# A change to a kernel

A Trainium2 kernel in raw Bass. Each change is traced through the code before it is run; then its result is given, and at the end why.

## The inputs

From the reference program:

~~~python
D_MODEL = 1024
BATCH = 1
SEQ = 1024
DEPTH = 1
HEAD_DIM = 64
N_Q_HEADS = 8
N_KV_HEADS = 2
Q_PER_KV = N_Q_HEADS // N_KV_HEADS
ATTN_WIDTH = N_Q_HEADS * HEAD_DIM
KV_WIDTH = N_KV_HEADS * HEAD_DIM
WINDOW = 128
ATTN_BLOCK = WINDOW
CONV_WIDTH = D_MODEL // 2
CONV_KERNEL = 31
MIX_WIDTH = ATTN_WIDTH + CONV_WIDTH
IN_WIDTH = ATTN_WIDTH + 2 * KV_WIDTH + 2 * CONV_WIDTH
N_EXPERTS = 32
TOP_K = 4
D_EXPERT = D_MODEL
SWIGLU_LIMIT = 7.0
SWIGLU_ALPHA = 1.702
EXPERT_BLOCK = 128
RMS_EPS = 1e-5
LN_EPS = 1e-5
kernel_name = "hymba_conformer_swa_sink_moe"
_drawn_inputs = setup_inputs
def setup_inputs(seed: int = 0) -> dict:
    key = jax.random.key(seed)
    ks = jax.random.split(key, 24)
    f32 = jnp.float32
    def nrm(k, shape, scale):
        return jax.random.normal(k, shape, f32) * scale
    L = DEPTH
    return {
        "x": nrm(ks[0], (BATCH, SEQ, D_MODEL), 1.0),
        "g_mix": 1.0 + nrm(ks[1], (L, D_MODEL), 0.02),
        "w_in": nrm(ks[2], (L, D_MODEL, IN_WIDTH), D_MODEL ** -0.5),
        "b_in": nrm(ks[3], (L, IN_WIDTH), 0.02),
        "sinks": nrm(ks[4], (L, N_Q_HEADS), 0.5),
        "w_dw": nrm(ks[5], (L, CONV_KERNEL, CONV_WIDTH), CONV_KERNEL ** -0.5),
        "b_dw": nrm(ks[6], (L, CONV_WIDTH), 0.02),
        "ln_g": 1.0 + nrm(ks[7], (L, CONV_WIDTH), 0.02),
        "ln_b": nrm(ks[8], (L, CONV_WIDTH), 0.02),
        "g_attn_out": 1.0 + nrm(ks[9], (L, ATTN_WIDTH), 0.02),
        "g_conv_out": 1.0 + nrm(ks[10], (L, CONV_WIDTH), 0.02),
        "w_out": nrm(ks[11], (L, MIX_WIDTH, D_MODEL), MIX_WIDTH ** -0.5),
        "b_out": nrm(ks[12], (L, D_MODEL), 0.02),
        "g_ffn": 1.0 + nrm(ks[13], (L, D_MODEL), 0.02),
        "w_router": nrm(ks[14], (L, D_MODEL, N_EXPERTS), D_MODEL ** -0.5),
        "b_router": nrm(ks[15], (L, N_EXPERTS), 0.01),
        "w1": nrm(ks[16], (L, N_EXPERTS, D_MODEL, 2 * D_EXPERT), D_MODEL ** -0.5),
        "b1": nrm(ks[17], (L, N_EXPERTS, 2 * D_EXPERT), 0.02),
        "w2": nrm(ks[18], (L, N_EXPERTS, D_EXPERT, D_MODEL), D_EXPERT ** -0.5),
        "b2": nrm(ks[19], (L, N_EXPERTS, D_MODEL), 0.02),
        "g_final": 1.0 + nrm(ks[20], (D_MODEL,), 0.02),
    }
def setup_inputs(seed=0):
    import zlib
    import numpy as np
    out = dict(_drawn_inputs(seed))
    spreads = {}
    factors = {'sinks': 4.76, 'b_router': 2.713, 'b1': 6.849, 'b2': 7.955, 'g_final': 2.95}
    for name, (base, spread) in spreads.items():
        noise = np.random.default_rng([zlib.crc32(name.encode()), seed]).standard_normal(out[name].shape)
        drawn = base * np.exp(spread * noise) if base else spread * noise
        out[name] = __import__('jax').numpy.asarray(drawn.astype(out[name].dtype))
    for name, factor in factors.items():
        out[name] = (out[name] * factor).astype(out[name].dtype)
    return out
~~~

## The kernel

This version passes the check below. Parts that the changes do not touch are left out, as marked.

~~~python
import concourse.bass as bass
from concourse import mybir
from contextlib import ExitStack
F32 = mybir.dt.float32
F16 = mybir.dt.float16
BF16 = mybir.dt.bfloat16
U32 = mybir.dt.uint32
I32 = mybir.dt.int32
ALU = mybir.AluOpType
ACT = mybir.ActivationFunctionType
AXX = mybir.AxisListType.X
P = 128
SEQ = 1024
D = 1024
T = SEQ // P
KC = D // P
# ... lines 17 to 19 left out
CT = CW // P
TAPS = 31
NE, TOPK = 32, 4
HALF = 512
UNIT = KC * HALF
KV_UNIT = KC * 256
RING = 3
MIX_UNITS = 6
W1_UNITS, W2_UNITS = 4, 2
ITEM_UNITS = W1_UNITS + W2_UNITS
ITEM_ROWS = 256
WIDTHS = (64, 96, 128, 160, 192, 224, 256)
ITEMS = NE + SEQ * TOPK // ITEM_ROWS
# ... lines 33 to 38 stand in the diff
W_SCALE, X_SCALE = 64.0, 16.0
Z_SCALE = W_SCALE * X_SCALE
LIMIT, ALPHA = 7.0, 1.702
EPS = 1e-5
SCORE_SCALE = HD ** -0.5
OUT_SCALE = X_SCALE * D ** 0.5
PARAMS = {}
_at = 0
for _name, _n in (("b_gate", CT), ("b_a", CT), ("b_q", GROUP), ("b_k", 1), ("w_dw", CT * TAPS), ("b_dw", CT),
                  ("ln_g", CT), ("ln_b", CT), ("g_attn", CT), ("g_conv", CT), ("sinks", HEADS)):
    PARAMS[_name] = (_at, _at + _n)
    _at += _n
N_PARAMS = _at
# ... lines 52 to 59 left out
def hymba_layer_kernel(nc, x, w_units, w_kv, params, rows, b_v, b_router, w_router, b1, b2, consts, table0, zeros, out):
    h_rows = nc.dram_tensor("h_rows", (SEQ + SPARE, D), F32, kind="Internal").ap()
    y_rows = nc.dram_tensor("y_rows", (SEQ + SPARE, D), F32, kind="Internal").ap()
    table = nc.dram_tensor("slot_table", (NE * SEQ, 2), U32, kind="Internal").ap()
    ctx = ExitStack()
    with ctx:
        def sem(name):
            return ctx.enter_context(nc.semaphore(name))
# ... lines 68 to 70 left out
        KB = 256
        arena = ctx.enter_context(nc.sbuf_tensor("arena", [P, 111 * KB + 192], F32))
        ps = ctx.enter_context(nc.psum_tensor("ps", [P, 8, HALF], F32))
        def view(word, shape, dt=F32):
            n = 1
            for s in shape:
                n *= s
            words = n * (4 if dt in (F32, U32, I32) else 2) // 4
            v = arena[:, int(word):int(word) + words]
            if dt != F32:
                v = v.bitcast(dt)
            if len(shape) == 2:
                v = v.rearrange("p (a b) -> p a b", a=shape[0])
            if len(shape) == 3:
                v = v.rearrange("p (a b c) -> p a b c", a=shape[0], b=shape[1])
            return v
        A, B, C, DD, G, E, K = 0, 32 * KB, 56 * KB, 65 * KB, 81 * KB, 93 * KB, 101 * KB
        u_hi = view(A, (KC, SEQ), F16)
        u_lo = view(A + 16 * KB, (KC, SEQ), F16)
        q_t = view(B, (GROUP, SEQ))
        k_t = view(B + 16 * KB, (SEQ,))
        v_sb = view(B + 20 * KB, (T, P))
        cu = [view(C, (TAPS - 1 + SEQ,)), view(C + TAPS - 1 + SEQ, (TAPS - 1 + SEQ,)),
              view(G, (TAPS - 1 + SEQ,)), view(G + TAPS - 1 + SEQ, (TAPS - 1 + SEQ,))]
        conv = view(DD, (CT, SEQ))
        tap_part = view(G + 2 * (TAPS - 1 + SEQ), (2, SEQ - DVE_TOKENS))
        x_in = view(G, (2, D))
        xn = view(G + 8 * KB, (D,))
        g_mix = view(E, (D,))
        band_f = view(E + 4 * KB, (2 * P,))
        sg = view(E, (2, HALF))
        mix_hi = view(A, (2 * CT, SEQ), F16)
        mix_lo = view(A + 16 * KB, (2 * CT, SEQ), F16)
        prob = view(G, (2, GROUP, 2 * P))
# ... lines 105 to 112 stand in the diff
        ht_lo = view(G + 10 * KB, (KC, P), F16)
        b2_sb = view(E, (D,))
        wr = view(E + 4 * KB, (KC * NE,))
        wr_hi = view(E + 5 * KB, (KC, NE), F16)
        wr_lo = view(E + 5.5 * KB, (KC, NE), F16)
        xg = view(A, (2, D))
        xt_hi = view(A + 8 * KB, (KC, ITEM_ROWS), F16)
        xt_lo = view(A + 12 * KB, (KC, ITEM_ROWS), F16)
        act_hi = view(A + 16 * KB, (KC, ITEM_ROWS), F16)
        act_lo = view(A + 20 * KB, (KC, ITEM_ROWS), F16)
        y_sb = view(A + 24 * KB, (2, D))
        b1_sb = view(C, (2 * KC, NE))
        g_top = view(C + 2 * KB, (KC, NE))
# ... lines 126 to 129 left out
        glu = view(DD, (2, ITEM_ROWS))
        lin = view(DD + 2 * KB, (2, ITEM_ROWS))
        sig = view(DD + 4 * KB, (2, ITEM_ROWS))
        gs = view(DD + 6 * KB, (2, ITEM_ROWS))
        act = view(DD + 8 * KB, (2, ITEM_ROWS))
        idx_all = view(DD + 10 * KB, (ITEMS, 2, 2), U32)
        idx_g = view(DD + 11 * KB, (2, 2), U32)
        idx_s = view(DD + 11 * KB + 4, (2, 2), U32)
        fin = view(B, (6, D))
        g_final = view(G, (D,))
# ... lines 140 to 160 left out
        rs = small((2, HALF))
        neg_sinks = small((HEADS,))
        ss1, rs1, ss2, rs2, ss3, rs3 = (small((T,)) for _ in range(6))
# ... lines 164 to 179 left out
        slots = view(DD + 13 * KB, (T, TOPK), U32)
        pay = view(DD + 13 * KB + 32, (T, TOPK * 2), U32)
        mb = view(DD + 13 * KB + 96, (T, NE), BF16)
        gt_sb = view(E + 7.5 * KB, (P,))
        cnt, xe, st, en = (small((1,)) for _ in range(4))
        itm = view(DD + 14 * KB, (4, ITEMS))
        mt, rr, t1 = (view(DD + 15 * KB + 64 * i, (EXTRA,)) for i in range(3))
        items = view(DD + 12 * KB, (4, ITEMS), I32)
        W_LAST = 3 * ITEMS
        raw_full = [sem(f"raw_full{s}") for s in range(RING)]
        hi_done, lo_dve, lo_pool, raw_scaled = sem("hi_done"), sem("lo_dve"), sem("lo_pool"), sem("raw_scaled_pool")
        c_in, g_in, xin = sem("consts_loaded"), sem("g_mix_loaded"), [sem("x_loaded0"), sem("x_loaded1")]
        step_pool, step_dve = sem("waits_passed_pool"), sem("waits_passed_dve")
        setup, eps_p = sem("setup_pool"), sem("eps_added")
        setup_d = sem("setup_dve")
        x_sq, x_rs, x_nd, x_tr, u_hd, u_ld = (sem(n) for n in ("x_squared", "x_rstd", "x_normed", "x_transposed", "u_hi_done", "u_lo_done"))
        proj, ev_a, ev_d = sem("proj_done"), sem("proj_read_act"), sem("proj_read_dve")
        tap_d, tap_p, tap_m = sem("taps_dve"), sem("taps_pool"), sem("tap_products_pool")
        mean_pe, sub_d, vsq_a, var_pe, ve_d, root_a, rstd_d = (sem(n) for n in ("mean_done", "centred", "centred_squared", "var_done", "var_copied", "root_done", "rstd_done"))
        y_d, sgm_a, z_p, s_d, csq_a, ms_pe, mse_d, m_d, mhi_a, mlo_p = (sem(n) for n in (
            "ln_scaled", "swish_sigmoid", "ln_affine", "swish_done", "branch_squared", "meansq_done", "meansq_copied", "branch_normed", "mix_hi_done", "mix_lo_done"))
        sc_pe, mx_d, nm_d, dsk_d, exp_a, den_d, rden_d, pn_p, pt_pe, pta, ptd, ot_pe, og_a = (sem(n) for n in (
# ... lines 202 to 208 stand in the diff
        init = sem("tables_initialised")
        cnt_pe, it_d, st_pe, row_pe, items_ready = (sem(n) for n in ("counts_done", "item_step", "starts_done", "item_rows_done", "items_ready"))
        b1_in, b1_t, idx_in, lists_ready, clr = sem("b1_loaded"), sem("b1_tables"), sem("lists_loaded"), sem("lists_ready"), sem("expert_cleared")
        used, xt_ready, xt_hd, t_done = (sem(n) for n in ("units_used", "xt_ready", "xt_hi_done", "rows_transposed"))
        ig, is_, xg_in = sem("idx_gather"), sem("idx_scatter"), [sem("rows_gathered0"), sem("rows_gathered1")]
        dch, sig_a, ahi_a, yd, ysc = sem("dve_expert_step"), sem("sigmoid_done"), sem("act_hi_done"), sem("y_done"), [sem("y_scattered0"), sem("y_scattered1")]
        f_in = [sem(f"final_loaded{i}") for i in range(6)]
        gf_in, f_sq, f_rs, f_d, f_st = (sem(n) for n in ("g_final_loaded", "final_squared", "final_rstd", "final_done", "final_stored"))
        block = ctx.enter_context(nc.Block())
        def unit_cols(u):
            return KV_UNIT if u == 3 else UNIT
        def proj_reader(n):
            if n < 16:
                c, r = n // 4, n % 4
                return (ev_a, 2 * c + r + 1) if r < 2 else (ev_d, 2 * c + r - 1)
            return (ev_a, 8 + n - 15) if n < 26 else (ev_d, 8 + n - 25)
        def wait_mix_unit_used(e, u):
            e.wait_ge(*((proj, (8, 16, 24, 28)[u]) if u < 4 else (out_pe, 2 * T)))
# ... lines 227 to 238 left out
        def split_lo(e, slot, a, b, done):
            e.scalar_tensor_tensor(out=wlo[:, slot, a:b], in0=raw[:, slot, a:b], scalar=W_SCALE,
                                   in1=whi[:, slot, a:b], op0=ALU.mult, op1=ALU.subtract).then_inc(done, 1)
        def mixer_split(e, u):
            slot, n = u % RING, unit_cols(u)
            if u >= RING:
                wait_mix_unit_used(e, u - RING)
            if e is act_engine[0]:
                e.wait_ge(raw_full[slot], 16 * (u // RING + 1))
                split_hi(e, u, slot, n)
            else:
                e.wait_ge(hi_done, u + 1)
                cut = DVE_SPLIT * n // UNIT
                if e is dve_engine[0]:
                    split_lo(e, slot, 0, cut, lo_dve)
                else:
                    split_lo_pool(e, u + 1, slot, cut, n)
        act_engine, dve_engine, pool_engine = [None], [None], [None]
        def after_waits(e):
            e.sem_inc(step_pool if e is pool_engine[0] else step_dve, 1)
        def item_hi(e, i, v):
            e.wait_ge(used, i * ITEM_UNITS + (v - 2))
            e.wait_ge(raw_full[v % RING], i * 32 + 16 * (3 + v // RING))
            split_hi(e, v, v % RING, UNIT)
        def item_lo_dve(e, i, v):
            e.wait_ge(hi_done, i * ITEM_UNITS + (MIX_UNITS + v + 1))
            split_lo(e, v % RING, 0, DVE_SPLIT, lo_dve)
        def item_lo_pool(e, i, v):
            e.wait_ge(hi_done, i * ITEM_UNITS + (MIX_UNITS + v + 1))
            after_waits(e)
            split_lo_pool(e, i * ITEM_UNITS + (MIX_UNITS + v + 1), v % RING, DVE_SPLIT, UNIT)
        DCH0 = 8
        CLIPPED, MADE, SPLIT = (4, 11, 19, 27), (7, 15, 23, 31), (12, 20, 28, 32)
        items_flat = items.rearrange("p a b -> p (a b)")
        N_CONST_DMAS = 16 * 5
        @block.sync
        def _(e):
# ... lines 276 to 296 left out
            e.dma_start(h_rows[SEQ:SEQ + SPARE, :], zeros).then_inc(init, 16)
            e.dma_start(y_rows[SEQ:SEQ + SPARE, :], zeros).then_inc(init, 16)
            for u in range(3, 8):
                load_unit(u)
            e.wait_ge(ot_pe, 2 * T)
            e.wait_ge(ms_pe, 4)
            e.dma_start(b_out, rows[1]).then_inc(r_in, 16)
            e.dma_start(g_ffn, rows[2]).then_inc(r_in, 16)
            e.dma_start(b2_sb[0:NE, :], b2).then_inc(r_in, 16)
            e.dma_start(wr, w_router).then_inc(r_in, 16)
            e.wait_ge(mhi_a, 4 * CT)
            e.wait_ge(mlo_p, 4 * CT)
            e.dma_start(b1_sb.rearrange("p a b -> p (a b)"), b1).then_inc(b1_in, 16)
            def first_item(v):
# ... lines 311 to 321 stand in the diff
                if t == T:
                    first_item(2)
# ... lines 324 to 330 stand in the diff
                        e.wait_ge(s, i * ITEM_UNITS + (MIX_UNITS + v - 2))
                    src = w_units[bass.ds(expert * ITEM_UNITS + (MIX_UNITS - 1 + v), 1)].rearrange("a p n -> p (a n)")
                    e.dma_start(raw[:, v % RING, :], src).then_inc(raw_full[v % RING], 16)
            e.wait_ge(scat, 16 * TOPK * T)
            src = table.rearrange("(x s p) w -> p x s w", p=P, s=SEQ // P)
            for blk in range(2):
                e.dma_start(idx_all[:, 0:NE, blk, :], src[:, :, blk, :]).then_inc(idx_in, 16)
            e.wait_ge(items_ready, 1)
            last_item = e.value_load(items_flat[0:1, W_LAST:W_LAST + 1], min_val=NE - 1, max_val=ITEMS - 1)
            with e.If(last_item > NE - 1):
                for k in range(NE, ITEMS):
                    row = e.value_load(items_flat[0:1, ITEMS + k:ITEMS + k + 1], min_val=0, max_val=(NE - 1) * SEQ + 3 * ITEM_ROWS)
                    src = table[bass.ds(row, ITEM_ROWS), :].rearrange("(b p) w -> p b w", p=P)
# ... lines 344 to 363 left out
            for t in range(T):
                if t >= 6:
                    e.wait_ge(f_st, 16 * (t - 5))
                e.dma_start(fin[:, t % 6, :], y_rows[t * P:(t + 1) * P, :]).then_inc(f_in[t % 6], 16)
# ... lines 368 to 375 left out
        def _(e):
# ... lines 377 to 390 left out
            for u in range(4):
                slot = u % RING
                wait_split(e, u)
                for tile in range(4 if u < 3 else 1):
                    for half in range(2):
# ... lines 396 to 398 left out
                        wide = HALF if u < 3 else 256
                        for k in range(KC):
                            at = k * wide + tile * P
                            toks = slice(half * HALF, (half + 1) * HALF)
# ... lines 403 to 417 left out
            def channel_mean(bank, src, done):
                for j in range(CT):
                    last = e.matmul(ps[:, bank, :], mean_w, src[:, j, :], start=(j == 0), stop=(j == CT - 1))
                last.then_inc(done, 1)
# ... lines 422 to 462 left out
            for h in range(2):
                channel_mean(7 - h, conv[:, :, h * HALF:(h + 1) * HALF], mean_pe)
# ... lines 465 to 481 left out
            def out_half(t, half):
                slot = (4 + half) % RING
                if t == 0:
                    wait_split(e, 4 + half)
                    e.wait_ge(mlo_p, 4 * CT)
                    e.wait_ge(exp_a, 5 * 2 * T)
                if t >= 2 and half == 0:
                    e.wait_ge(x2_d, t - 1)
                toks = slice(t * P, (t + 1) * P)
                for c in range(2 * CT):
                    at = c * HALF
                    last = product(ps[:, 2 * (t % 2) + half, :], mix_hi[:, c, toks], mix_lo[:, c, toks],
                                   whi[:, slot, at:at + HALF], wlo[:, slot, at:at + HALF], c == 0, c == 2 * CT - 1)
                last.then_inc(out_pe, 1)
            def h_t(t):
                e.wait_ge(h_d, t + 1)
# ... lines 498 to 500 left out
                else:
                    e.wait_ge(htl, t)
                for k in range(KC):
                    last = e.transpose(ps[:, 4 + k // 4, (k % 4) * P:(k % 4 + 1) * P],
                                       h_sb[:, t % 2, k * P:(k + 1) * P], cs["ident"])
                last.then_inc(tr_pe, 1)
            def router(t):
                e.wait_ge(htl, t + 1)
# ... lines 509 to 511 left out
                else:
                    e.wait_ge(rc, t)
# ... lines 514 to 516 left out
                last.then_inc(rt_pe, 1)
            def positions(t):
                e.wait_ge(ra, 11 * (t + 1))
# ... lines 520 to 522 left out
                e.transpose(ps[0:NE, 6, P:2 * P], gates_g, cs["ident"]).then_inc(gt_pe, 1)
            def gate_bias(t, half):
                e.wait_ge(rc, t + 1)
                if t == 0 and half == 0:
                    e.wait_ge(mse_d, 4)
                elif half or t:
                    e.wait_ge(acc_d, 2 * t + half)
                e.matmul(ps[:, 7, :], gt_sb[0:NE, :], b2_sb[0:NE, half * HALF:(half + 1) * HALF],
                         start=True, stop=True).then_inc(gb_pe, 1)
            e.wait_ge(r_in, 64)
# ... lines 533 to 560 left out
            def transpose_rows(i, n):
                e.wait_ge(xg_in[0], i * 16 + 32)
                e.wait_ge(xg_in[1], i * 16 + 32)
                e.wait_ge(dch, i * 32 + (DCH0 + CLIPPED[2]))
# ... lines 565 to 567 left out
            def up(u, width):
                slot, pair = u % RING, 2 * (u % 2)
                for tile in range(4):
                    for k in range(KC):
                        at = k * HALF + tile * P
# ... lines 573 to 576 left out
            def all_up(i, width):
                for u in range(W1_UNITS):
                    e.wait_ge(lo_dve, i * ITEM_UNITS + (MIX_UNITS + u + 1))
                    e.wait_ge(lo_pool, i * ITEM_UNITS + (MIX_UNITS + u + 1))
                    if u >= 2:
                        e.wait_ge(dch, i * 32 + (DCH0 + CLIPPED[u - 2]))
# ... lines 583 to 594 left out
            def down(half, blk, first, last_k):
                slot = (W1_UNITS + half) % RING
                for k in range(first, last_k):
                    at = k * HALF
                    toks = slice(blk * P, (blk + 1) * P)
                    last = product(ps[:, 4 + 2 * half + blk, :], act_hi[:, k, toks], act_lo[:, k, toks],
                                   whi[:, slot, at:at + HALF], wlo[:, slot, at:at + HALF], k == 0, k == KC - 1)
                return last
            def item(i, n_last):
# ... lines 604 to 609 left out
                for half in range(W2_UNITS):
                    e.wait_ge(lo_dve, i * ITEM_UNITS + (MIX_UNITS + W1_UNITS + half + 1))
                    e.wait_ge(lo_pool, i * ITEM_UNITS + (MIX_UNITS + W1_UNITS + half + 1))
                    if half == 0:
                        e.wait_ge(dch, i * 32 + (DCH0 + SPLIT[2]))
# ... lines 615 to 619 left out
                    if half == 0:
                        e.wait_ge(dch, i * 32 + (DCH0 + SPLIT[3]))
# ... lines 622 to 628 left out
            e.wait_ge(dch, DCH0)
# ... lines 630 to 635 left out
        def _(e):
            act_engine[0] = e
            e.wait_ge(c_in, N_CONST_DMAS)
            for t in range(T + 1):
                if t < T:
# ... lines 641 to 643 left out
                    e.activation(conv[:, t % 4, :], x_in[:, t % 2, :], ACT.Square,
                                 accum_out=ss1[:, t:t + 1]).then_inc(x_sq, 1)
# ... lines 646 to 651 left out
            for n in range(26):
# ... lines 653 to 661 left out
                elif n >= 16:
                    j = n // 2 - 8
                    if n < 24:
                        e.activation(q_t[:, j, half * HALF:(half + 1) * HALF], bank, ACT.Identity, scale=1.0 / Z_SCALE,
                                     bias=par["b_q"][:, j:j + 1]).then_inc(ev_a, 1)
                    else:
                        e.activation(k_t[:, half * HALF:(half + 1) * HALF], bank, ACT.Identity, scale=1.0 / Z_SCALE,
# ... lines 669 to 672 left out
            def centred_squares(h):
                for j in range(CT):
# ... lines 675 to 677 left out
                    e.activation(sq[:, j, :], conv[:, j, h * HALF:(h + 1) * HALF], ACT.Square).then_inc(vsq_a, 1)
            def exps(n):
# ... lines 680 to 685 left out
                for j in range(GROUP):
                    src = ps[:, 2 * (n % 2) + j // 2, (j % 2) * 2 * P + lo:(j % 2 + 1) * 2 * P]
                    e.activation(prob[:, n % 2, j, lo:2 * P], src, ACT.Exp, scale=SCORE_SCALE,
                                 bias=nm[:, n % 2, j:j + 1], accum_out=rsum[:, n % 2, j:j + 1]).then_inc(exp_a, 1)
# ... lines 690 to 694 left out
            def swish(h):
                for j in range(CT):
# ... lines 697 to 699 left out
                    e.activation(sq[:, j, :], conv[:, j, h * HALF:(h + 1) * HALF], ACT.Sigmoid,
                                 scale=par["ln_g"][:, j:j + 1], bias=par["ln_b"][:, j:j + 1]).then_inc(sgm_a, 1)
                for j in range(CT):
                    e.wait_ge(s_d, CT * h + j + 1)
                    e.activation(sq[:, j, :], conv[:, j, h * HALF:(h + 1) * HALF], ACT.Square).then_inc(csq_a, 1)
            def head_squares(h):
                e.wait_ge(og_a, 8 * (h + 1))
                e.wait_ge(ms_pe, 2 + h)
                for j in range(CT):
                    e.activation(sq[:, j, :], heads[h][:, j, :], ACT.Square).then_inc(csq_a, 1)
            def mixed_hi(i):
                h = i % 2
                root(h, 3 + i)
                for j in range(CT):
                    src = conv[:, j, h * HALF:(h + 1) * HALF] if i < 2 else heads[h][:, j, :]
                    e.wait_ge(m_d, CT * i + j + 1)
                    e.activation(mix_hi[:, j + (CT if i < 2 else 0), h * HALF:(h + 1) * HALF], src, ACT.Copy).then_inc(mhi_a, 1)
# ... lines 717 to 722 left out
            for n in range(2 * T):
# ... lines 724 to 734 left out
                if n == 8:
                    e.wait_ge(mlo_p, 2 * CT)
# ... lines 737 to 748 left out
                if n == 10:
                    mixed_hi(2)
            head_squares(1)
            mixed_hi(3)
            def h_hi(t):
                e.wait_ge(tr_pe, t + 1)
                if t:
                    e.wait_ge(rt_pe, t)
                e.activation(ht_hi, ps[:, 4:6, :].rearrange("p a (k c) -> p (a k) c", c=P), ACT.Copy, scale=X_SCALE).then_inc(hth, 1)
            for t in range(T + 1):
                if t >= 1:
                    h_hi(t - 1)
                if t < T:
                    e.wait_ge(x2_d, t + 1)
# ... lines 763 to 769 stand in the diff
            mixer_split(e, 7)
            mixer_split(e, 8)
            def rows_hi(i):
                e.wait_ge(t_done, i + 1)
                e.activation(xt_hi[:, :, 0:P], ps[:, 6:8, :].rearrange("p a (k c) -> p (a k) c", c=P),
                             ACT.Copy, scale=X_SCALE).then_inc(xt_hd, 1)
            def sigmoid(i, u):
                e.wait_ge(dch, i * 32 + (DCH0 + CLIPPED[u]))
                e.activation(sig, glu, ACT.Sigmoid, scale=ALPHA / Z_SCALE).then_inc(sig_a, 1)
            def act_high(i, u):
                e.wait_ge(dch, i * 32 + (DCH0 + MADE[u]))
                e.activation(act_hi[:, 2 * u:2 * u + 2, :], act, ACT.Copy).then_inc(ahi_a, 1)
            def item(i, n_last):
                for u in range(3):
# ... lines 784 to 799 left out
            for t in range(T):
# ... lines 801 to 803 left out
                e.activation(xg[:, t % 2, :], fin[:, t % 6, :], ACT.Square, accum_out=ss3[:, t:t + 1]).then_inc(f_sq, 1)
        @block.vector
        def _(e):
# ... lines 807 to 829 left out
            def glu_tile(c):
                for half in range(2):
                    e.wait_ge(proj, 4 * c + 3 + half)
                    e.wait_ge(ev_a, 2 * c + half + 1)
                    e.scalar_tensor_tensor(out=cu[c][:, TAPS - 1 + half * HALF:TAPS - 1 + (half + 1) * HALF],
# ... lines 835 to 837 left out
            def tap(c, k):
                dst, w = conv[:, c, 0:DVE_TOKENS], par["w_dw"][:, c * TAPS + k:c * TAPS + k + 1]
                src = cu[c][:, k:k + DVE_TOKENS]
                if k == 0:
                    ins = e.tensor_scalar(dst, src, w, par["b_dw"][:, c:c + 1], ALU.mult, ALU.add)
                else:
                    e.wait_ge(tap_d, c * TAPS + k)
                    ins = e.scalar_tensor_tensor(out=dst, in0=src, scalar=w, in1=dst, op0=ALU.mult, op1=ALU.add)
                ins.then_inc(tap_d, 1)
# ... lines 847 to 858 left out
            def centre(h):
                e.wait_ge(mean_pe, h + 1)
                for j in range(CT):
                    c = conv[:, j, h * HALF:(h + 1) * HALF]
# ... lines 863 to 876 left out
            def plus_eps(src_done, k, bank, h, done):
                e.wait_ge(src_done, k)
                e.tensor_scalar(rs[:, h, :], ps[:, bank, :], EPS, None, ALU.add).then_inc(done, 1)
# ... lines 880 to 883 left out
            def ln_and_swish(h):
                for j in range(CT):
                    c = conv[:, j, h * HALF:(h + 1) * HALF]
                    e.tensor_tensor(c, c, rs[:, h, :], ALU.mult).then_inc(y_d, 1)
                for j in range(CT):
                    c = conv[:, j, h * HALF:(h + 1) * HALF]
                    e.wait_ge(z_p, CT * h + j + 1)
                    e.tensor_tensor(c, c, sq[:, j, :], ALU.mult).then_inc(s_d, 1)
            def branch_norm(i):
# ... lines 893 to 896 left out
                for j in range(CT):
                    c = conv[:, j, h * HALF:(h + 1) * HALF] if i < 2 else heads[h][:, j, :]
# ... lines 899 to 927 left out
                if n + 2 < 2 * T:
                    row_max(n + 2)
                if n == 0:
                    ln_and_swish(0)
                if n == 2:
                    branch_norm(0)
                    ln_and_swish(1)
                if n == 4:
                    branch_norm(1)
                if n == 10:
                    branch_norm(2)
            branch_norm(3)
            mixer_split(e, 6)
# ... lines 941 to 952 stand in the diff
                src = ps[:, 4:6, :].rearrange("p a (k c) -> p (a k) c", c=P)
                e.scalar_tensor_tensor(out=ht_lo, in0=src, scalar=X_SCALE, in1=ht_hi, op0=ALU.mult, op1=ALU.subtract).then_inc(htl, 1)
            def route(t):
                k = 11 * t
                def step(ins, n):
                    ins.then_inc(ra, 1)
                    e.wait_ge(ra, k + n)
                e.wait_ge(rt_pe, t + 1)
                step(e.scalar_tensor_tensor(out=lg, in0=ps[:, 6, 0:NE], scalar=1.0 / Z_SCALE, in1=br_sb, op0=ALU.mult, op1=ALU.add), 1)
                step(e.max(mx8, lg), 2)
                step(e.max_index(ix8, mx8, lg), 3)
                step(e.tensor_copy(ixf, ix8[:, 0:TOPK]), 4)
                step(e.tensor_scalar(nm0, mx8[:, 0:1], -1.0, None, ALU.mult), 5)
                step(e.tensor_tensor(oh[:, t % 2, :, :], cs["iota"].unsqueeze(1).to_broadcast([P, TOPK, NE]),
# ... lines 967 to 972 stand in the diff
                step(e.tensor_scalar(gates, ex, rse, None, ALU.mult), 9)
                step(e.tensor_tensor(gk, oh[:, t % 2, :, :], gates.unsqueeze(2).to_broadcast([P, TOPK, NE]), ALU.mult), 10)
                if t:
                    e.wait_ge(gt_pe, t)
                step(e.tensor_reduce(gates_g, gk.rearrange("p k e -> p e k"), AXX, ALU.add), 11)
            def place(t):
                def step(ins, n):
                    ins.then_inc(rb, 1)
                    e.wait_ge(rb, 4 * t + n)
                e.wait_ge(gt_pe, t + 1)
                step(e.tensor_tensor(posb, ps[:, 6, NE:2 * NE], cs["base"], ALU.add), 1)
                step(e.tensor_tensor(gk, oh[:, t % 2, :, :], posb.unsqueeze(1).to_broadcast([P, TOPK, NE]), ALU.mult), 2)
                step(e.tensor_reduce(slf, gk, AXX, ALU.add), 3)
                step(e.tensor_copy(slots[:, t, :], slf), 4)
                if t:
                    e.wait_ge(gb_pe, 2 * t)
# ... lines 989 to 995 stand in the diff
                if 3 <= t:
                    add_bias(t - 3, 0)
                if 1 <= t <= T:
                    h_low(t - 1)
                if 2 <= t <= T + 1:
# ... lines 1001 to 1015 stand in the diff
                if 1 <= t <= T:
# ... lines 1017 to 1022 stand in the diff
            q = slice(0, NE)
            e.wait_ge(cnt_pe, 1)
            step(e.tensor_copy(cnt[q], ps[q, 6, 2 * P:2 * P + 1]), 1)
            step(e.tensor_scalar(xe[q], cnt[q], float(ITEM_ROWS), None, ALU.is_gt), 2)
            step(e.scalar_tensor_tensor(out=xe[q], in0=cnt[q], scalar=2.0 * ITEM_ROWS, in1=xe[q], op0=ALU.is_gt, op1=ALU.add), 3)
            step(e.scalar_tensor_tensor(out=xe[q], in0=cnt[q], scalar=3.0 * ITEM_ROWS, in1=xe[q], op0=ALU.is_gt, op1=ALU.add), 4)
            e.wait_ge(st_pe, 1)
            step(e.tensor_copy(st[q], ps[q, 6, 2 * P + 2:2 * P + 3]), 5)
            step(e.tensor_tensor(en[q], st[q], xe[q], ALU.add), 6)
            step(e.tensor_scalar(mt[q], cs["extra"][q], st[q], None, ALU.is_ge), 7)
            step(e.scalar_tensor_tensor(out=mt[q], in0=cs["extra"][q], scalar=en[q], in1=mt[q], op0=ALU.is_lt, op1=ALU.mult), 8)
            step(e.tensor_scalar(rr[q], cs["extra"][q], st[q], 1.0, ALU.subtract, ALU.add), 9)
            step(e.tensor_scalar(itm[q, 0, NE:ITEMS], mt[q], cs["e"][q], None, ALU.mult), 10)
            step(e.tensor_copy(itm[q, 0, 0:NE], cs["item_e"][q, 0:NE]), 11)
            step(e.tensor_scalar(t1[q], rr[q], float(ITEM_ROWS), cs["e_row"][q], ALU.mult, ALU.add), 12)
            step(e.tensor_tensor(itm[q, 1, NE:ITEMS], t1[q], mt[q], ALU.mult), 13)
            step(e.tensor_copy(itm[q, 1, 0:NE], cs["item_row"][q, 0:NE]), 14)
            step(e.tensor_scalar(t1[q], rr[q], -float(ITEM_ROWS), cnt[q], ALU.mult, ALU.add), 15)
            step(e.tensor_tensor(itm[q, 2, NE:ITEMS], t1[q], mt[q], ALU.mult), 16)
            step(e.tensor_scalar(itm[q, 2, 0:NE], cs["eye"][q], cnt[q], None, ALU.mult), 17)
            step(e.tensor_scalar(itm[q, 3, :], cs["item_e"][q], 0.0, xe[q], ALU.mult, ALU.add), 18)
            e.wait_ge(row_pe, 1)
            row = ps[0:1, 7, 0:4 * ITEMS]
            step(e.tensor_copy(items_flat[0:1, 0:2 * ITEMS], row[:, 0:2 * ITEMS]), 19)
            step(e.tensor_scalar(items_flat[0:1, 2 * ITEMS:3 * ITEMS], row[:, 2 * ITEMS:3 * ITEMS], float(ITEM_ROWS), None, ALU.min), 20)
            e.tensor_scalar(items_flat[0:1, 3 * ITEMS:4 * ITEMS], row[:, 3 * ITEMS:4 * ITEMS], float(NE - 1), None, ALU.add).then_inc(items_ready, 1)
            mixer_split(e, 7)
            e.wait_ge(dch, DCH0)
# ... lines 1051 to 1069 left out
            def clip(i, u, expert, w):
                e.wait_ge(used, i * ITEM_UNITS + (u + 1))
                e.wait_ge(dch, i * 32 + (DCH0 + (MADE[u - 1] if u else 0)))
                for p in range(2):
                    bank, j = 2 * (u % 2) + p, 2 * u + p
                    e.tensor_scalar(glu[:, p, 0:w], ps[:, bank, 0:w], g_top[:, j, bass.ds(expert, 1)],
                                    g_add[:, j, bass.ds(expert, 1)], ALU.min, ALU.add).then_inc(dch, 1)
                    e.tensor_scalar(lin[:, p, 0:w], ps[:, bank, ITEM_ROWS:ITEM_ROWS + w], l_top[:, j, bass.ds(expert, 1)],
                                    l_low[:, j, bass.ds(expert, 1)], ALU.min, ALU.max).then_inc(dch, 1)
            def make(i, u, expert, w):
                e.wait_ge(sig_a, i * 4 + (u + 1))
                e.scalar_tensor_tensor(out=gs[:, :, 0:w], in0=glu[:, :, 0:w], scalar=X_SCALE / Z_SCALE ** 2, in1=sig[:, :, 0:w],
                                       op0=ALU.mult, op1=ALU.mult).then_inc(dch, 1)
                e.wait_ge(dch, i * 32 + (DCH0 + MADE[u] - 2))
                for p in range(2):
                    e.scalar_tensor_tensor(out=act[:, p, 0:w], in0=lin[:, p, 0:w], scalar=l_add[:, 2 * u + p, bass.ds(expert, 1)],
                                           in1=gs[:, p, 0:w], op0=ALU.add, op1=ALU.mult).then_inc(dch, 1)
            def act_low(i, u, w):
                e.wait_ge(ahi_a, i * 4 + (u + 1))
                e.tensor_tensor(act_lo[:, 2 * u:2 * u + 2, 0:w], act[:, :, 0:w], act_hi[:, 2 * u:2 * u + 2, 0:w],
                                ALU.subtract).then_inc(dch, 1)
            def output(i, half, w):
# ... lines 1092 to 1096 left out
                for blk in reversed(range(w // P)):
                    last = e.tensor_scalar(y_sb[:, blk, half * HALF:(half + 1) * HALF], ps[:, 4 + 2 * half + blk, :], gate[blk],
# ... lines 1099 to 1143 left out
        def _(e):
# ... lines 1145 to 1153 left out
            def rstd(dst, src, k):
                e.tensor_scalar(dst, src, D * EPS, 0.0, ALU.add, ALU.add).then_inc(eps_p, 1)
# ... lines 1156 to 1165 left out
            e.tensor_copy(before_b, cs["before"]).then_inc(setup, 1)
# ... lines 1167 to 1191 left out
            def affine(h):
                for j in range(CT):
                    c = conv[:, j, h * HALF:(h + 1) * HALF]
                    e.wait_ge(sgm_a, CT * h + j + 1)
                    e.tensor_scalar(c, c, par["ln_g"][:, j:j + 1], par["ln_b"][:, j:j + 1], ALU.mult, ALU.add).then_inc(z_p, 1)
            def mixed_lo(i):
                h = i % 2
                for j in range(CT):
                    src = conv[:, j, h * HALF:(h + 1) * HALF] if i < 2 else heads[h][:, j, :]
                    at = j + (CT if i < 2 else 0)
                    e.wait_ge(mhi_a, CT * i + j + 1)
                    e.tensor_tensor(mix_lo[:, at, h * HALF:(h + 1) * HALF], src, mix_hi[:, at, h * HALF:(h + 1) * HALF],
                                    ALU.subtract).then_inc(mlo_p, 1)
# ... lines 1205 to 1215 left out
                if n == 4:
                    mixed_lo(1)
                if n == 10:
                    mixed_lo(2)
            mixed_lo(3)
            mixer_split(e, 6)
            e.wait_ge(r_in, 64)
            e.tensor_scalar(g_ffn, g_ffn, D ** 0.5, 0.0, ALU.mult, ALU.add).then_inc(setup, 1)
            e.tensor_scalar(wr_hi.rearrange("p a b -> p (a b)"), wr, W_SCALE, 0.0, ALU.mult, ALU.add).then_inc(setup, 1)
            e.wait_ge(setup, 12)
            token = pay.rearrange("p t (k w) -> p t k w", w=2)
            e.tensor_copy(token[:, :, :, 0], cs["token"].unsqueeze(2).to_broadcast([P, T, TOPK])).then_inc(setup, 1)
            e.tensor_scalar(wr, wr, W_SCALE, 0.0, ALU.mult, ALU.add).then_inc(setup, 1)
# ... lines 1229 to 1236 stand in the diff
                if t == 0:
                    e.wait_ge(init, 48)
                for k in range(TOPK):
# ... lines 1240 to 1252 stand in the diff
                    e.tensor_scalar(g_top, bg, -Z_SCALE, LIMIT * Z_SCALE, ALU.mult, ALU.add).then_inc(b1_t, 1)
                    e.tensor_scalar(g_add, bg, Z_SCALE, 0.0, ALU.mult, ALU.add).then_inc(b1_t, 1)
                    e.tensor_scalar(l_top, bl, -Z_SCALE, LIMIT * Z_SCALE, ALU.mult, ALU.add).then_inc(b1_t, 1)
                    e.tensor_scalar(l_low, bl, -Z_SCALE, -LIMIT * Z_SCALE, ALU.mult, ALU.add).then_inc(b1_t, 1)
                    e.tensor_scalar(l_add, bl, Z_SCALE, Z_SCALE, ALU.mult, ALU.add).then_inc(b1_t, 1)
                if t >= 2:
                    store_slots(t - 2)
            mixer_split(e, 7)
            e.wait_ge(items_ready, 1)
            last_item = e.value_load(items_flat[0:1, W_LAST:W_LAST + 1], min_val=NE - 1, max_val=ITEMS - 1)
            e.wait_ge(lists_ready, 1)
            def gather(blk, rows=P):
                e.indirect_dma_start(xg[0:rows, blk, :], None, h_rows, bass.IndirectOffsetOnAxis(ap=idx_g[0:rows, blk, 0:1], axis=0)).then_inc(xg_in[blk], 16)
            def scatter(blk, rows=P):
                e.indirect_dma_start(y_rows, bass.IndirectOffsetOnAxis(ap=idx_s[0:rows, blk, 0:1], axis=0), y_sb[0:rows, blk, :], None,
# ... lines 1268 to 1286 left out
                e.wait_ge(yd, i * 2 + 2)
                after_waits(e)
                scatter(0)
                with e.If(n > P):
                    scatter(1)
                with e.Else():
                    scatter(1, FEW)
            def item(i, n_last):
                n = e.value_load(items_flat[0:1, bass.ds(i + 2 * ITEMS, 1)], min_val=0, max_val=ITEM_ROWS)
                if not n_last:
                    n_next = e.value_load(items_flat[0:1, bass.ds(i + (2 * ITEMS + 1), 1)], min_val=0, max_val=ITEM_ROWS)
                    e.wait_ge(t_done, i + 1)
                    after_waits(e)
                    fetch_rows(i + 1, n_next)
                for v in range(2, 6 if n_last else 8):
                    item_lo_pool(e, i, v)
                scatter_rows(i, n, i * 16 + 16)
            e.wait_ge(h_st, 16 * T)
            e.wait_ge(out_pe, 2 * T)
            fetch_rows(0)
            e.wait_ge(acc_st, 16 * T)
            e.tensor_copy(idx_s.rearrange("p a b -> p (a b)"), idx_all[:, 0, :, :].rearrange("p b w -> p (b w)")).then_inc(is_, 1)
            e.wait_ge(is_, 1)
            e.wait_ge(dch, DCH0)
            scatter(0, FEW)
            scatter(1, FEW)
            with e.Fori(0, last_item) as i:
                item(i, False)
            item(last_item, True)
            e.wait_ge(gf_in, 16)
            e.tensor_scalar(g_final, g_final, D ** 0.5, 0.0, ALU.mult, ALU.add).then_inc(f_rs, 1)
            for t in range(T):
                e.wait_ge(f_sq, t + 1)
                rstd(rs3[:, t:t + 1], ss3[:, t:t + 1], 2 * T + t + 1).then_inc(f_rs, 1)
def _constants(np):
    c = np.zeros((P, N_CONSTS), np.float32)
    def put(name, a):
# ... lines 1324 to 1347 left out
def kernel(**inputs):
# ... lines 1349 to 1361 left out
    units = [chunks(m) for m in (glu_cols[0], glu_cols[1], q_cols, wo[:, :HALF], wo[:, HALF:])]
    up = w1.reshape(NE, KC, P, W1_UNITS, 2, P, 2).transpose(0, 3, 2, 1, 4, 6, 5).reshape(NE, W1_UNITS, P, UNIT)
    down = w2.reshape(NE, KC, P, W2_UNITS, HALF).transpose(0, 3, 2, 1, 4).reshape(NE, W2_UNITS, P, UNIT)
# ... lines 1365 to 1376 left out
    rows = np.stack([np.broadcast_to(v, (P, D)) for v in (a["g_mix"][0], a["b_out"][0], a["g_ffn"][0], a["g_final"])])
# ... lines 1378 to 1380 left out
    arrays = {
# ... lines 1382 to 1384 left out
        "zeros": np.zeros((SPARE, D), np.float32),
# ... lines 1386 to 1389 left out
    out = nc.dram_tensor("out", (SEQ, D), F32, kind="ExternalOutput").ap()
    hymba_layer_kernel(nc, *args, out)
    r = run(nc, [arrays], core_ids=[0])
    return r.results[0]["out"].reshape(1, SEQ, D)
~~~

## The check

Each version is built for the chip and then run in the instruction-level simulator with its race detector on. The run must end, and the outputs must be finite and agree with the reference within bounds. A version can fail by a data race, a semaphore race, a deadlock, NaN or inf, wrong values, a read of memory that it has not written, or a refusal by the build. The simulator fills memory that was never written with NaN and refuses most reads of bytes that still belong to an earlier tile. The race detector takes semaphore waits and drains, with what follows from them, as order. Queue order serves between TensorE's matmuls and transposes, except in the row-tile case below; on another engine it does not order a compute instruction's write after an earlier compute instruction's read, whatever the distance. It also counts as data races, when nothing orders them, two engines on one PSUM bank and 32-partition quadrant, reads included; two matmuls from different row tiles of one tiling mode into one bank and quadrant; and two Pool instructions in which different Q7 cores both read or both write the same 16 partitions, the cores being counted from each operand's start partition. A wait on an engine's compute instruction covers its earlier compute instructions. Most reads of SBUF or PSUM bytes last written under another tensor's name are refused, padding included.

## Change 1, to the kernel above

~~~diff
--- before.py
+++ after.py
@@ -33,6 +33,7 @@
 EXTRA = ITEMS - NE
 DVE_TOKENS = 832
 GLU_EVERY = 18
+XR = 6
 FEW = 16
 SPARE = ITEM_ROWS
 DVE_SPLIT = 2304
@@ -105,8 +106,8 @@
         prob_t = view(G + 8 * KB, (2, HALF))
         sq = view(E, (CT, HALF))
         heads = [view(C, (CT, HALF)), view(DD, (CT, HALF))]
-        xr = view(B, (4, D))
-        h_sb = view(B + 16 * KB, (2, D))
+        xr = view(B, (XR, D))
+        h_sb = view(DD, (2, D))
         b_out = view(G, (D,))
         g_ffn = view(G + 4 * KB, (D,))
         ht_hi = view(G + 8 * KB, (KC, P), F16)
@@ -202,7 +203,7 @@
             "scores_done", "row_max", "neg_max", "sink_shift", "exp_done", "denominator", "rden", "probs_normed", "probs_transposed", "prob_t_act", "prob_t_dve", "heads_done", "heads_read"))
         r_in, xr_in, xb_p, out_pe, x2_d, x2sq, rs2_p, h_d, h_st, tr_pe, hth, htl = (sem(n) for n in (
             "route_consts", "xr_loaded", "xb_done", "out_done", "x2_done", "x2_squared", "x2_rstd", "h_done", "h_stored", "h_transposed", "ht_hi_done", "ht_lo_done"))
-        xr_s = [sem(f"xr_loaded{i}") for i in range(4)]
+        xr_s = [sem(f"xr_loaded{i}") for i in range(XR)]
         rt_pe, ra, ea, gt_pe, rc, gb_pe, acc_d, acc_st, scat = (sem(n) for n in (
             "router_done", "route_step", "gate_exp", "gates_transposed", "gates_t_copied", "gate_bias_done", "acc_done", "acc_stored", "slots_stored"))
         rb = sem("slot_step")
@@ -311,11 +312,15 @@
                 for s in (hi_done, lo_dve, lo_pool):
                     e.wait_ge(s, MIX_UNITS + v - 2)
                 e.dma_start(raw[:, v % RING, :], w_units[MIX_UNITS - 1 + v]).then_inc(raw_full[v % RING], 16)
+            def load_residual(t):
+                if t >= XR:
+                    e.wait_ge(acc_st, 16 * (t - XR + 1))
+                e.dma_start(xr[:, t % XR, :], x[t * P:(t + 1) * P, :]).then_inc(xr_s[t % XR], 16)
+            load_residual(0)
+            load_residual(1)
             for t in range(T + 3):
-                if t < T:
-                    if t >= 4:
-                        e.wait_ge(acc_st, 16 * (t - 3))
-                    e.dma_start(xr[:, t % 4, :], x[t * P:(t + 1) * P, :]).then_inc(xr_s[t % 4], 16)
+                if t + 2 < T:
+                    load_residual(t + 2)
                 if 1 <= t <= T:
                     e.wait_ge(h_d, t)
                     e.dma_start(h_rows[(t - 1) * P:t * P, :], h_sb[:, (t - 1) % 2, :]).then_inc(h_st, 16)
@@ -324,7 +329,7 @@
                     first_item(3)
                 if t >= 3:
                     e.wait_ge(acc_d, 2 * (t - 2))
-                    e.dma_start(y_rows[(t - 3) * P:(t - 2) * P, :], xr[:, (t - 3) % 4, :]).then_inc(acc_st, 16)
+                    e.dma_start(y_rows[(t - 3) * P:(t - 2) * P, :], xr[:, (t - 3) % XR, :]).then_inc(acc_st, 16)
             def item_weights(i, expert, first=0):
                 for v in range(first, ITEM_UNITS):
                     for s in (hi_done, lo_dve, lo_pool):
@@ -763,7 +768,7 @@
                     if t >= 2:
                         e.wait_ge(tr_pe, t - 1)
                         e.wait_ge(h_st, 16 * (t - 1))
-                    e.activation(h_sb[:, t % 2, :], xr[:, t % 4, :], ACT.Square, accum_out=ss2[:, t:t + 1]).then_inc(x2sq, 1)
+                    e.activation(h_sb[:, t % 2, :], xr[:, t % XR, :], ACT.Square, accum_out=ss2[:, t:t + 1]).then_inc(x2sq, 1)
                 if t >= 1:
                     e.wait_ge(ra, 11 * (t - 1) + 5)
                     e.activation(ex, mx8[:, 0:TOPK], ACT.Exp, bias=nm0, accum_out=se).then_inc(ea, 1)
@@ -941,12 +946,12 @@
             def residual(t):
                 e.wait_ge(out_pe, 2 * (t + 1))
                 e.wait_ge(xb_p, t + 1)
-                c = xr[:, t % 4, :]
+                c = xr[:, t % XR, :]
                 e.scalar_tensor_tensor(out=c, in0=ps[:, 2 * (t % 2):2 * (t % 2) + 2, :].rearrange("p a b -> p (a b)"),
                                        scalar=1.0 / Z_SCALE, in1=c, op0=ALU.mult, op1=ALU.add).then_inc(x2_d, 1)
             def normed(t):
                 e.wait_ge(rs2_p, t + 1)
-                e.scalar_tensor_tensor(out=h_sb[:, t % 2, :], in0=xr[:, t % 4, :], scalar=rs2[:, t:t + 1], in1=g_ffn,
+                e.scalar_tensor_tensor(out=h_sb[:, t % 2, :], in0=xr[:, t % XR, :], scalar=rs2[:, t:t + 1], in1=g_ffn,
                                        op0=ALU.mult, op1=ALU.mult).then_inc(h_d, 1)
             def h_low(t):
                 e.wait_ge(hth, t + 1)
@@ -967,6 +972,11 @@
                                      ixf.unsqueeze(2).to_broadcast([P, TOPK, NE]), ALU.is_equal), 6)
                 with nc.allow_low_precision(reason="zeros and ones"):
                     step(e.tensor_reduce(mb[:, t, :], oh[:, t % 2, :, :].rearrange("p k e -> p e k"), AXX, ALU.add), 7)
+            def route_gates(t):
+                k = 11 * t
+                def step(ins, n):
+                    ins.then_inc(ra, 1)
+                    e.wait_ge(ra, k + n)
                 e.wait_ge(ea, t + 1)
                 step(e.reciprocal(rse, se), 8)
                 gates = pay[:, t, :].rearrange("p (k w) -> p k w", w=2)[:, :, 1].bitcast(F32)
@@ -989,7 +999,7 @@
                 e.tensor_copy(gt_sb[0:NE, :], ps[0:NE, 6, P:2 * P]).then_inc(rc, 1)
             def add_bias(t, half):
                 e.wait_ge(gb_pe, 2 * t + half + 1)
-                c = xr[:, t % 4, half * HALF:(half + 1) * HALF]
+                c = xr[:, t % XR, half * HALF:(half + 1) * HALF]
                 e.tensor_tensor(c, c, ps[:, 7, :], ALU.add).then_inc(acc_d, 1)
             e.wait_ge(b1_t, 1)
             for t in range(T + 3):
@@ -1001,15 +1011,13 @@
                     place(t - 2)
                 if 3 <= t:
                     add_bias(t - 3, 1)
-                if t == 1:
-                    e.wait_ge(mlo_p, 4 * CT)
-                    for a in (glu, lin, act):
-                        e.memset(a, 0.0).then_inc(dch, 1)
                 if t == T:
                     for a in (xt_hi, xt_lo, act_hi):
                         e.memset(a, 0.0).then_inc(dch, 1)
                 if t == T + 1:
-                    for a in (act_lo, y_sb):
+                    e.wait_ge(tr_pe, T)
+                    e.wait_ge(h_st, 16 * T)
+                    for a in (act_lo, y_sb, glu, lin, act):
                         e.memset(a, 0.0).then_inc(dch, 1)
                 if t < T:
                     residual(t)
@@ -1017,6 +1025,8 @@
                     route(t - 1)
                 if t < T:
                     normed(t)
+                if 1 <= t <= T:
+                    route_gates(t - 1)
             def step(ins, n):
                 ins.then_inc(it_d, 1)
                 e.wait_ge(it_d, n)
@@ -1229,8 +1239,8 @@
             e.wait_ge(setup, 14)
             e.tensor_tensor(wr_lo.rearrange("p a b -> p (a b)"), wr, wr_hi.rearrange("p a b -> p (a b)"), ALU.subtract).then_inc(b1_t, 1)
             def residual_bias(t):
-                e.wait_ge(xr_s[t % 4], 16 * (t // 4 + 1))
-                c = xr[:, t % 4, :]
+                e.wait_ge(xr_s[t % XR], 16 * (t // XR + 1))
+                c = xr[:, t % XR, :]
                 e.tensor_tensor(c, c, b_out, ALU.add).then_inc(xb_p, 1)
             def store_slots(t):
                 e.wait_ge(rb, 4 * (t + 1))
@@ -1240,13 +1250,12 @@
                     e.indirect_dma_start(table, bass.IndirectOffsetOnAxis(ap=slots[:, t, k:k + 1], axis=0),
                                          pay[:, t, 2 * k:2 * k + 2], None).then_inc(scat, 16)
             residual_bias(0)
-            residual_bias(1)
             for t in range(T + 2):
                 if t < T:
                     e.wait_ge(x2sq, t + 1)
                     rstd(rs2[:, t:t + 1], ss2[:, t:t + 1], T + t + 1).then_inc(rs2_p, 1)
-                if t + 2 < T:
-                    residual_bias(t + 2)
+                if t + 1 < T:
+                    residual_bias(t + 1)
                 if t == 1:
                     e.wait_ge(b1_in, 16)
                     bg, bl = b1_sb[:, 0:KC, :], b1_sb[:, KC:2 * KC, :]
~~~

### Trace

1. Hunks in order.
- `XR = 6` is added.
- `xr` becomes `view(B, (XR, D))`; `h_sb` moves from B + 16 KB to DD.
- `xr_s` grows from 4 to 6 semaphores.
- SP: `load_residual` runs two tiles ahead, and its `acc_st` wait uses XR.
- The y store, ACT Square, `residual`, `normed`, `add_bias` and `residual_bias` index `t % XR`.
- `route` is cut after step 7; steps 8 to 11 become `route_gates`, called after `normed`.
- Memsets of `glu`, `lin`, `act` move from `t == 1` to `t == T + 1`, with waits on `tr_pe` and `h_st`; the `mlo_p` wait goes.
- Pool: `residual_bias` runs one tile ahead, not two.

2. Space. KB is 256 words, so one `(D,)` fp32 row is 4 KB. `xr` takes 24 KB, B up to C exactly (32 to 56 KB). `h_sb` takes 8 KB at DD to DD + 8 KB. The arena does not grow. Six more-or-fewer semaphores means two added, far from the Trainium skill's 256 per core on what is printed.

3. New slots `xr[4]` and `xr[5]` lie on `k_t` and `v_sb`. Can a load land while attention still reads them? SP passes `e.wait_ge(ot_pe, 2 * T)` before `load_residual(0)`. `v_sb` is read by the head products and `k_t` by the score products before them, all on PE, and a wait on PE covers earlier PE instructions. The writers of both are consumed by PE first. Closed by that wait.

4. Load reuse. Loads 0 and 1 go before the loop; loop t = 0 to 5 loads 2 to 7. Loads 6 and 7 reuse slots 0 and 1. Load 6, at loop 4, waits `acc_st` 16; only the store of tile 0 (loop 3) has been issued by then, so 16 is that store whole. Load 7, at loop 5, waits 32, with exactly two stores issued. No partial count of a later DMA can fill either value.
   `xr_s[0]` gets 16 from load 0 and 32 from load 6; Pool waits 16 for t = 0 and 32 for t = 6. Load 6 follows the store of tile 0, which follows Pool's first wait through `xb_p`, `x2_d` and `acc_d`. No semaphore race.

5. Does SP stall in a circle? Load 6 needs `acc_d` 2, from `add_bias(0, ·)` in DVE iteration 3. DVE needs tile 6 only in iteration 6, through Pool's `residual_bias(6)` in Pool iteration 5. Load 7 needs the store of tile 1, after `acc_d` 4 from DVE iteration 4, and is used in iteration 7. No circle.

6. Pool runs one ahead. `residual_bias(0)` goes up front; iteration t waits `x2sq` t+1, issues rstd, then `residual_bias(t + 1)`. DVE `residual(t + 1)` waits `xb_p` t+2. `x2sq` t+1 needs only `residual(t)`. Could `store_slots(t - 2)` block it? It waits `rb` 4(t−1), which `place(t - 2)` gives in DVE iteration t, before `residual(t)`. For the next Pool iteration nothing later is needed. For t = 1, `b1_in` 16 comes from a DMA issued before the loop. Counts: `xb_p` reaches 8 (1 + 7). Closed.

7. `h_sb` at DD lies on `heads[1]`, and on `conv`. The first write is ACT's Square into `h_sb[:, 0, :]`. Readers of `heads[1]`: ACT `head_squares(1)` and `mixed_hi(3)`, Pool `mixed_lo(3)`, and DVE `branch_norm(3)` upstream. ACT waits `x2_d` 1; DVE's `residual(0)` waits `out_pe` 2; PE's `out_half(0, ·)` has `e.wait_ge(mlo_p, 4 * CT)`. Pool's last `mixed_lo` waits `mhi_a` and so covers ACT's own reads, and `mhi_a` follows `m_d`. Thus ACT's write after its own earlier read is also ordered by semaphores, not by queue. The same chain covers `h_sb[:, 1, :]`.

8. What else is in DD to DD + 8 KB during routing? `glu`, `lin`, `sig` and `gs`; `act` is at DD + 8 KB, and `idx_all` and the slot buffers start at DD + 10 KB and beyond. Formerly the memset at `t == 1` would have overwritten `h_sb[:, 0, :]`; it has moved. At `t == T + 1` the memsets hit DD to DD + 4 KB and DD + 8 to 10 KB. Readers of `h_sb[:, 0, :]` are the PE transposes and the h_rows stores. DVE waits `tr_pe` 8 and `h_st` 128, each the full total, so no partial count passes. ACT's Square writes precede `normed` through `x2sq` and `rs2_p`, and DVE's own `normed` writes precede the PE reads through `h_d`. `sig` is written by ACT only after `dch` DCH0 + CLIPPED, after these waits; `gs` is written by DVE later still. Closed.

9. Can DVE hang on these waits? `h_low(7)` in iteration 8 needs `hth` 8, hence `tr_pe` 8 already. `h_st` 128 needs SP's store at loop 8, which waits `h_d` 8 (iteration 7) and sits before `first_item(2)`. SP reaches loop 8 after `acc_d` 10, given in DVE iteration 7. No circle.

10. The `dch` count: before, 3 + 3 + 2 = 8; now 3 + 5 = 8, so `DCH0` holds. The printed users wait for the full DCH0 or more. Did the removed `mlo_p` wait serve others? `residual(0)` in iteration 0 waits `out_pe` 2, which implies `mlo_p` 4·CT, so later DVE writes into DD, such as `mb` or `act`, keep that order. `act` and `glu` are still written in full before ACT reads them whole.

11. The route split. For t = 1, DVE does `residual(1)`, `route(0)` steps 1 to 7, `normed(1)`, `route_gates(0)` steps 8 to 11. `ra` runs 7, then 11; `normed` does not touch it. ACT does Square(1) before `e.wait_ge(ra, 11 * (t - 1) + 5)`, so `normed(1)` needs nothing from Exp(0). Does `normed(t)` need PE's `positions(t - 1)`, which now comes later? Its chain is `rs2_p`, `x2sq`, then `x2_d` from `residual(t)`, `tr_pe` t−1 and `h_st` 16(t−1); none uses `ra` 11t. PE's loop order is left out, but `residual(t)` (needing `out_pe`) and `h_low(t - 1)` (needing `tr_pe` t) are already passed on DVE. Last trip, t = 8: no `normed`, `route(7)` then `route_gates(7)`; `ra` ends at 88.

12. Scratch across the split. `mx8` and `nm0` are rewritten in `route(t)` only after `route_gates(t - 1)` waited `ea` t, so ACT has read them. `ex` and `se` are rewritten by ACT after `ra` 11t+5, later than steps 8 and 9 of the previous tile. `gk` and `oh` keep their step waits; `place(t - 2)` runs before `route(t - 1)` and uses the other `oh` half. `gates` is defined inside `route_gates`, and `step` and `k` are redefined there. `normed` touches no PSUM, so bank 6 sees no new pairing.

13. `xr` against itself: `normed(t)` reads and `add_bias(t)` writes on DVE, ordered through `h_d`, PE and `gb_pe`. ACT's Square read is ordered through `x2sq` and `rs2_p`. Final loads into `fin` reuse all 24 KB; `y_rows` scatters on Pool follow `acc_st` 128. The SP waits before them are left out, but the loads read the scattered rows.

14. Weighing. No fault was found in ordering, counts, initialisation or values. The riskiest access is the late memset of `glu` and `lin` over `h_sb[:, 0, :]`, closed by `e.wait_ge(tr_pe, T)` with `e.wait_ge(h_st, 16 * T)`; next is Square's first write over `heads[1]`, closed by `out_half`'s `mlo_p` wait. The remaining doubt is in left-out PE lines. The forecast is a pass.

Verdict before the run: it passes the check (chance of passing: 88 in 100).

### Result

The version failed with a semaphore race.

~~~text
SemaphoreRace: Activation (I-9456) waits for semaphore $166 h_stored >= 16, which can be met by SP (I-107) (incremented it to 16) and also by SP (I-110) (incremented it to 32): on hardware the wait may pass after either.
~~~

## Trying a fix

Activation's wait for `h_stored` at 16 is its t = 2 wait before Square. I-107 is SP's store of tile 0; I-110, likely the store of tile 1, waits only `h_d` 2, which does not need that ACT wait. Before, loop 2 issued load 2 after store 0, and Pool's `residual_bias(2)` waited for load 2 before giving `rs2_p` 2. Likely that ordered store 1 after store 0: by the Trainium skill's DMA page, a DMA's semaphore write follows earlier writes of its engine. `load_residual(t + 2)` and Pool's shorter lead removed this: loads 2 and 3 precede store 0. The repair must order each store after its predecessor's full increment. A wait on SP covers every ACT threshold. `acc_st` needs none: its SP waits equal all issued stores.

~~~diff
--- before.py
+++ after.py
@@ -324,4 +324,6 @@
                 if 1 <= t <= T:
                     e.wait_ge(h_d, t)
+                    if t > 1:
+                        e.wait_ge(h_st, 16 * (t - 1))
                     e.dma_start(h_rows[(t - 1) * P:t * P, :], h_sb[:, (t - 1) % 2, :]).then_inc(h_st, 16)
                 if t == T:
~~~

Store 1 now follows all 16 increments of store 0, and likewise up to store 7, so no later store can meet an earlier ACT wait out of order. Each new SP wait names exactly the stores already issued, so it cannot close a circle, and totals stay 128. Space is unchanged. The remaining risk is another ordering that the moved loads supplied, or a fault in left-out lines, hidden by this first error. Chance of passing: 85 in 100.

The patched version passed the check.

The run confirms that ordering each `h_st` increment after the previous full count satisfies the detector; the patched version was not run on a chip. It does not test the account of load 2, which the try marked likely. The patch cures the fault and keeps the change. It gives up overlap of successive `h_rows` stores, and SP's later loads wait behind it. The try's "must order each store after its predecessor's full increment" is too strict: ordering a store after the ACT wait that does not count it would serve as well. Store 7 has that order already, so the wait in loop 8 is likely unneeded: `normed(7)` already follows ACT's last wait.

## Why change 1 failed

The rule comes from the Trainium skill's DMA page: two DMAs in flight on one semaphore can fill a count with partial increments. An increment that the wait did not count is safe once it is ordered after the wait or after the counted increments.

In the kernel before the change, loop t issued load t after the store of tile t − 2, and Pool passed that load's `xr_s` wait before it could release the store of tile t − 1. By the same page, a completion increment lands only after the engine's earlier writes, across its queues, and loads and stores of 128 partitions use all 16 engines. This gave the second kind of order for t = 2 to 7, enough for every ACT threshold. That the detector follows this rule is likely, not shown.

A chip can be harmed: Square(2) may overwrite `h_sb[:, 0, :]` while tile 0's store still reads it.

The trace in hindsight. No step tested the failing wait. Step 11 lists "`tr_pe` t−1 and `h_st` 16(t−1)" as links in a chain and asks only whether they block. It never asked whether 16(t−1) identifies the first t−1 stores. Step 4 did apply the partial-count test to `acc_st`, and rightly closed it; step 8 waited for the full total 128, also rightly. Steps 4 and 6 checked the earlier loads and Pool's shorter lead for slot reuse and for stalls, but not for the order that the old positions had given the stores. Step 7 treated the move of `h_sb` as a question of the first write; the reuse of slot 0 by Square(2) was left unvisited. Step 6's "`x2sq` t+1 needs only `residual(t)`" was false: from t = 2 on, ACT also waits for `tr_pe` and for `h_st` at 16(t−1), the failing wait, before Square(t). Step 14's "No fault was found in ordering, counts" was therefore unsupported, and its forecast was false. Its "The remaining doubt is in left-out PE lines" was false too: the stores, their `h_d` wait and ACT's `h_st` wait are all printed.

To carry over. When a change moves a DMA ahead of others in its queue, or moves a wait on it, ask which other completions that wait also covered. Then count, for each wait on a shared semaphore, the DMAs that may already be issued on it; a wait for less than their full total does not by itself show which of them landed, even if the line is unchanged, unless the waiting engine already knows that the counted ones landed, or each increment that it does not count is ordered after the counted ones or after the wait.
